# A change to a kernel

A Trainium2 kernel in raw Bass. Each change is traced through the code before it is run; then its result is given, and at the end why.

## The inputs

From the reference program:

~~~python
D_MODEL = 1024
BATCH = 1
SEQ = 256
DEPTH = 2
HEAD_DIM = 64
HEADS_PER_GROUP = 8
DILATION_GROUPS = ((128, 1), (512, 4), (2048, 16))
N_GROUPS = len(DILATION_GROUPS)
N_ATTN_HEADS = N_GROUPS * HEADS_PER_GROUP
QKV_WIDTH = N_ATTN_HEADS * HEAD_DIM
ATTN_OUT = HEADS_PER_GROUP * HEAD_DIM
CONV_WIDTH = D_MODEL
CONV_K = 3
D_FF = ((8 * D_MODEL // 3) + 127) // 128 * 128
IN_WIDTH = 3 * QKV_WIDTH + 3 * CONV_WIDTH + 2 * D_MODEL
NUM_BUCKETS = 32
MAX_DISTANCE = 2048
BLOCK = 128
N_SUB = 3
EPS = 1e-6
NEG_INF = -1e30
DEPTH_2 = 1
CHUNK = 64
N_HEADS = 16
N_KV_HEADS = 4
WINDOW = 128
WINDOW_CHUNKS = WINDOW // CHUNK
N_BUCKETS = 32
MAX_DISTANCE_2 = 128
LRU_WIDTH = D_MODEL
LRU_BLOCKS = 16
LRU_BLOCK = LRU_WIDTH // LRU_BLOCKS
CONV_WIDTH_2 = 4
LRU_C = 8.0
D_FF_2 = 2816
RMS_EPS = 1e-6
Q_W = N_HEADS * HEAD_DIM
KV_W = N_KV_HEADS * HEAD_DIM
IN_W = Q_W + 2 * KV_W + 2 * LRU_WIDTH
N_BRANCHES = 2
NEG_INF_2 = -1e30
_drawn_inputs = setup_inputs
def setup_inputs(seed=0):
    out = dict(first_inputs(seed))
    for name, value in second_inputs(seed + 1).items():
        if name != "x":
            out[name + "_2"] = value
    return out
def setup_inputs(seed=0):
    import zlib
    import numpy as np
    out = dict(_drawn_inputs(seed))
    spreads = {}
    factors = {'rg_a_b_2': 4.374, 'attn_sinks_2': 8.0, 'ffn2_post_g_2': 3.552}
    for name, (base, spread) in spreads.items():
        noise = np.random.default_rng([zlib.crc32(name.encode()), seed]).standard_normal(out[name].shape)
        drawn = base * np.exp(spread * noise) if base else spread * noise
        out[name] = __import__('jax').numpy.asarray(drawn.astype(out[name].dtype))
    for name, factor in factors.items():
        out[name] = (out[name] * factor).astype(out[name].dtype)
    return out
~~~

## The kernel

This version passes the check below. Parts that the changes do not touch are left out, as marked.

~~~python
import itertools
import math
from contextlib import ExitStack
import concourse.bass as bass
from concourse import mybir
F32 = mybir.dt.float32
F32R = mybir.dt.float32r
ALU = mybir.AluOpType
ACT = mybir.ActivationFunctionType
AX = mybir.AxisListType.X
P = 128
T = 256
D = 1024
KC = D // P
FF = 2816
UC = 256
# ... lines 17 to 22 left out
ADA_UNITS = 3 * D // UC
# ... lines 24 to 26 left out
NORMS = len(STAGES)
PAIRS = 8
# ... lines 29 to 34 stand in the diff
V_ADA = 0
V_NORM = 72
# ... lines 37 to 42 left out
V_BA = 344
V_BX = 352
# ... lines 45 to 77 left out
SLOT, PREV, RAW_FULL = slot_tables()
# ... lines 79 to 105 left out
def stat_events():
# ... lines 107 to 116 left out
    return {e: i for i, e in enumerate(ev)}
STAT = stat_events()
# ... lines 119 to 125 stand in the diff
        return "act", sum(by_act(*q) for q in tiles) + j + 1
    return "dve", sum(4 - by_act(*q) for q in tiles) + j - by_act(Aq, t) + 1
# ... lines 128 to 132 left out
def build(nc, a, out):
    ctx = ExitStack()
    with ctx:
        def sb(name, shape, dt=F32, where=None):
            return (where or ctx).enter_context(nc.sbuf_tensor(name, shape, dt))
        def sem(name):
            return ctx.enter_context(nc.semaphore(name))
        scr1 = nc.dram_tensor("bias_lines_1", (COPIES, 41 * 256), F32, kind="Internal").ap()
        scr2 = nc.dram_tensor("bias_lines_2", (16, 384), F32, kind="Internal").ap()
        scr_x = nc.dram_tensor("rows_in_order", (T, D), F32, kind="Internal").ap()
        scr_v = nc.dram_tensor("values_in_order", (T, UC), F32, kind="Internal").ap()
        raw = sb("raw", [P, 4, 2048])
        with ExitStack() as r:
            early = sb("early", [P, 6, 2048], F32, r)
        hi = sb("hi", [P, 3, 2048], F32R)
# ... lines 148 to 150 left out
        nl, nh = nn[:, 0, :, :], nn[:, 1, :, :]
        acc = sb("acc", [P, 3 * D])
        cH = sb("cH", [P, KC, T], F32R)
        cL = sb("cL", [P, KC, T], F32R)
        gate_b = sb("gate_b", [P, D])
        f1 = sb("f1", [P, 512])
        f2 = sb("f2", [P, 512])
        f3 = sb("f3", [P, 512])
        oH1 = sb("oH1", [P, 4, T], F32R)
# ... lines 160 to 166 stand in the diff
        z8 = sb("z8", [P, KC])
        rstd = sb("rstd", [P, len(STAT)])
# ... lines 169 to 178 left out
            S = sb("S", [P, 2, 768], F32, r)
# ... lines 180 to 183 left out
        with ExitStack() as r:
# ... lines 185 to 187 left out
            modt = sb("modt", [P, 16], F32, r)
            nsc = sb("nsc", [P, KC], F32, r)
# ... lines 190 to 220 left out
        with ExitStack() as r:
            xn_a = sb("xn_a", [P, D], F32, r)
# ... lines 223 to 229 stand in the diff
        xc, gl, ra, ig, lt, lw = (acc[:, i * 512:(i + 1) * 512] for i in range(6))
        S2 = S[:, :, 0:2 * 257]
        B2 = B[:, :, 0:2 * 257].rearrange("p r (g n) -> p r g n", g=2)
        def gate_home2(kind, j):
            return f2 if kind == "gc" else f3 if j % 2 else f1
# ... lines 235 to 251 left out
        def parts_of(n):
            c = SLOT[n]
            return (hi[:, c, :], lo[:, c, :]) if c < 3 else (w3[:, 0, :], w3[:, 1, :])
        hs = f3[:, :].rearrange("p (t f) -> p t f", t=2)
        sg = f1[:, :].rearrange("p (t f) -> p t f", t=2)
        PA = ctx.enter_context(nc.psum_tensor("PA", [P, 1024], F32))
        PB = ctx.enter_context(nc.psum_tensor("PB", [P, 1024], F32))
        PC = ctx.enter_context(nc.psum_tensor("PC", [P, 2048], F32))
# ... lines 260 to 265 stand in the diff
        PT = PB[:, 0:768]
        PT1 = PB[:, :].rearrange("p (e b q) -> p b e q", e=2, b=8)
# ... lines 268 to 275 stand in the diff
        def pair(i):
            return PB if i % 2 else PA
        def turned(i):
            return pair(i)[:, :].rearrange("p (t x) -> p t x", t=2)[:, :, 0:UC].rearrange("p t (f q) -> p t f q", f=2)
        def by_tile(h):
            return h.rearrange("p f (t q) -> p t f q", t=2)
# ... lines 282 to 288 stand in the diff
        sil_done, h32_done, hT_done = sem("sil_done"), sem("h32_done"), sem("hT_done")
        hH_done, hL_done = sem("hH_done"), sem("hL_done")
        x_in, x_done, sq_done, std_done = sem("x_in"), sem("x_done"), sem("sq_done"), sem("std_done")
        xn_done, tn_done, ua_done, ud_done = sem("xn_done"), sem("tn_done"), sem("ua_done"), sem("ud_done")
        nh_done, nl_done = sem("nh_done"), sem("nl_done")
        rs_done = sem("rs_done")
        gc_done = sem("gc_done")
        mod_done, mods_rdy = sem("mod_done"), sem("mods_rdy")
# ... lines 297 to 311 left out
        const_done, rowsT, vec_done, cs_done = sem("const_done"), sem("rowsT"), sem("vec_done"), sem("cs_done")
# ... lines 313 to 321 left out
        ada_v = a["ada_w"].rearrange("l (k p) f -> l p k f", p=P)
# ... lines 323 to 361 left out
        def in_order(v, Aq, t):
            return v[..., t::2] if Aq == 7 else v[..., t * P:(t + 1) * P]
# ... lines 364 to 369 left out
        @block.sync
        def _(sp):
# ... lines 372 to 385 stand in the diff
                p, u = unit
                n = ada_no(p, u)
                src = ada_v[p // 3][:, :, (p % 3) * 3 * D + u * UC:(p % 3) * 3 * D + (u + 1) * UC]
                if n in TWICE:
                    if n == TWICE[0]:
                        sp.wait_ge(lines_out, LINES_OUT)
                    else:
                        sp.wait_ge(ada_used, TWICE[0] + 1)
# ... lines 394 to 400 stand in the diff
            def ffn(s, g_v, u_v, d_v):
                b = BASE[s]
                mid, end = ffn_ada(s)
                def up(i, kh):
# ... lines 405 to 410 stand in the diff
                up(1, 1)
                load(b + down_unit(0), d_v[0])
                for i in range(NG - 2):
                    up(i + 2, 0)
# ... lines 415 to 429 left out
            def mixer(s, l):
# ... lines 431 to 441 left out
                for n in range(12):
                    c = 3 * QKV + n % 3 * D + n // 3 * UC
                    load(b + 18 + n, win_v[l][:, :, c:c + UC])
                    if n + 12 in MIX_ADA:
                        load_ada(mix_ada(s)[MIX_ADA.index(n + 12) + 1])
# ... lines 447 to 454 stand in the diff
                ffn(3 * l + 2, wg_v[2 * l + 1], wu_v[2 * l + 1], wd_v[2 * l + 1])
            ffn(6, *[v[0] for v in ffn2_v[0]])
            for n, c in enumerate([5, 4, 0, 6, 1, 10, 7, 2, 11, 8, 3, 12, 9]):
                load(BASE[7] + n, win2_v[0][:, :, c * UC:(c + 1) * UC])
            load(BASE[7] + 13, wgate2_v[0][:, :, D:D + UC])
            load(BASE[7] + 14, win2_v[0][:, :, 13 * UC:14 * UC])
# ... lines 461 to 464 left out
            for t in range(2):
                for h in range(2):
                    sp.wait_ge(x_done, x_ready(8, t, h))
                    sp.dma_start(out[t * P:(t + 1) * P, h * 512:(h + 1) * 512], x[:, t, h * 512:(h + 1) * 512])\
                        .then_inc(out_full, 16)
            sp.wait_ge(out_full, 64)
        @block.gpsimd
        def _(gp):
            gp.memset(ident[:, :], 0.0).then_inc(const_done, 1)
            gp.memset(ones[:, :], 1.0).then_inc(const_done, 1)
            gp.memset(eps[:, 0:1], EPS).then_inc(const_done, 1)
            gp.memset(eps[:, 1:2], 4 * EPS).then_inc(const_done, 1)
            gp.memset(z8[:, :], 0.0).then_inc(const_done, 1)
            gp.memset(cpad[:, :, 0:4], 0.0).then_inc(const_done, 1)
            gp.wait_ge(const_done, 6)
            gp.memset(relt1[32:33, :], 1.0).then_inc(const_done, 1)
            gp.wait_ge(const_done, 7)
            gp.affine_select(out=ident[:, :], in_=ident[:, :], compare_op=ALU.not_equal, fill=1.0,
                             base=0, pattern=[[-1, P]], channel_multiplier=1).then_inc(const_done, 1)
            def load_gate(s):
                if s:
                    gp.wait_ge(x_done, x_ready(s - 1, 1, 1))
                if s < 6:
                    l, sub = divmod(s, 3)
                    src = a["ada_b"][l:l + 1, sub * 3 * D + 2 * D:sub * 3 * D + 3 * D]
                else:
                    src = a[("ffn1_post_g_2", "mix_post_g_2", "ffn2_post_g_2")[s - 6]]
                gp.dma_start(gate_b[:, :], src.to_broadcast([P, D])).then_inc(gb_full, 16)
            gp.wait_ge(hi_done, 2)
# ... lines 494 to 499 left out
            gp.dma_start(sinks[:, :], a["attn_sinks_2"].to_broadcast([P, 16])).then_inc(sink_full, 16)
            gp.wait_ge(lines_out, LINES_OUT)
            def load_bias(n, free):
                gp.wait_ge(*free)
                src = bass.AP(scr2.tensor, 2 * n * 384, [[1, P], [384, 2], [1, 256]])
                gp.dma_start(B2[:, n % 2, :, 1:257], src).then_inc(b_full[n % 2], 16)
# ... lines 506 to 556 left out
        def _(act):
            A = nc.scalar.activation
            def split(n):
                act.wait_ge(raw_full[n % 3], RAW_FULL[n])
                if PREV[n] >= 0:
                    act.wait_ge(unit_done, finished(PREV[n]))
                A(parts_of(n)[0], raw_of(n), ACT.Copy).then_inc(hi_done, 1)
            def after(n):
                act.wait_ge(unit_done, finished(n))
            def ones_wide():
                A(ones_w[:, :], ident[:, :], ACT.Identity, scale=0.0, bias=1.0).then_inc(ones_rdy, 1)
            def gate_high(p):
                act.wait_ge(ada_used, ada_no(p, 11) + 1)
                A(gate_hi, acc[:, 2 * D:3 * D], ACT.Copy).then_inc(gate_h, 1)
            sums = itertools.count(1)
            def row_first(e, source, ready, k):
# ... lines 573 to 576 left out
                A(rowsq[:, E, 2:3], rowsq[:, E, 0:1], ACT.Identity, scale=k / D,
                  bias=eps[:, (0 if k == 1.0 else 1):(1 if k == 1.0 else 2)]).then_inc(sq_done, 1)
# ... lines 579 to 594 left out
            def next_stats(s, t):
                norm_x(s + 1, t, lambda h: act.wait_ge(x_done, x_ready(s, t, h, True)))
            def half_of(t):
                return lambda h: x[:, t, h * 512:(h + 1) * 512]
            def norm_x(Aq, t, ready):
                row_std(("n", Aq, t), half_of(t), ready, 1.0)
            def apply(Aq, t, between=None):
                ub = norm_tiles(Aq)[1]
# ... lines 603 to 609 stand in the diff
                    return A(ub[:, c, :], PC[:, t * D + c * P:t * D + (c + 1) * P], ACT.Identity,
                             scale=gain[:, c:c + 1], bias=(z8 if shift is None else shift)[:, c:c + 1])
                def high(j):
                    who, count = evicted(Aq, t, j)
                    act.wait_ge(ua_done if who == "act" else ud_done, count)
                    A(in_order(nh[:, 2 * j:2 * j + 2, :], Aq, t), ub[:, 2 * j:2 * j + 2, :], ACT.Copy)\
                        .then_inc(nh_done, 1)
                evict(0)
                evict(1).then_inc(ua_done, 1)
                evict(2)
                high(0)
                evict(3).then_inc(ua_done, 1)
                if by_act(Aq, t) == 4:
                    act.wait_ge(tn_done, 4 * Aq + 2 * t + 2)
                    evict(4)
                high(1)
                if between is not None:
                    between()
                if by_act(Aq, t) == 4:
                    evict(5).then_inc(ua_done, 1)
                    evict(6)
                high(2)
# ... lines 632 to 637 stand in the diff
                    for t in range(2):
                        next_stats(s, t)
                        if t == 0:
                            act.wait_ge(mod_rowed, Aq)
                            A(acc[:, 0:512], MOD_ROWS, ACT.Copy).then_inc(mod_copied, 1)
# ... lines 643 to 733 left out
            def exps(s):
                act.wait_ge(lg_done, AT2 + s + 1)
                for e in range(2):
                    i = A(logits2(s)[:, e, :], logits2(s)[:, e, :], ACT.Exp,
                          bias=negm[:, s % 4, e:e + 1], accum_out=ssum[:, s % 4, e:e + 1])
                i.then_inc(ex_done, 1)
            def pair_weights_out(l, n):
# ... lines 741 to 743 left out
                A(pT1[:, :].rearrange("p (b e q) -> p b e q", b=8, e=2), PT1, ACT.Copy).then_inc(pt_done, 1)
# ... lines 745 to 750 left out
            def chunk_high(n, c, oH):
                act.wait_ge(av_done, 2 * n + 2)
                A(oH[:, c, :], OB, ACT.Copy).then_inc(oh_done, 1)
            def tail(s, at, units, banks, to_gate, gbias, mH, m32, n0, *per_chunk):
                b = BASE[s] + at
                for n, (kind, j) in enumerate(units):
# ... lines 757 to 764 left out
                    if kind in ("ga", "gc"):
                        dst = to_gate(kind, j)
                        if gbias is None:
                            A(dst[:, :], banks[n], ACT.Tanh, scale=0.5).then_inc(sg_done, 1)
# ... lines 769 to 774 left out
                    elif kind == "yc":
                        act.wait_ge(m32_done, n0 + j + 1)
                        A(mH[:, 2 * j:2 * j + 2, :].rearrange("p c t -> p (c t)"), m32[:, :], ACT.Copy,
                          scale=0.5).then_inc(mH_done, 1)
                    if last:
                        split(b + n + 4)
                    elif kind != "yc":
                        split(b + n + 3)
                A(spare[:, :], eps[:, 0:1], ACT.Sqrt)
            def mixer_behind(s):
                def behind():
                    split(BASE[s] + 2)
# ... lines 787 to 792 stand in the diff
            A(cs[:, :], PA[:, 512:512 + KC], ACT.Silu).then_inc(cs_done, 1)
            act.dma_start(rows[0:72, 0, :], a["ada_b"][0].rearrange("(r f) -> r f", f=P)).then_inc(in_full, 16)
# ... lines 795 to 799 left out
            for n, name in enumerate(("ffn1_pre_g_2", "ffn1_post_g_2", "mix_pre_g_2", "mix_post_g_2",
# ... lines 801 to 803 left out
            act.dma_start(rows[48:80, 2, :], a["conv_w_2"].rearrange("l s (r f) -> (l s r) f", f=P)).then_inc(in_full, 16)
            for n, name in enumerate(("conv_b_2", "rg_a_b_2", "rg_x_b_2", "lru_lambda_2")):
# ... lines 806 to 820 stand in the diff
            A(lamk[:, 1, :], lamk[:, 0, :], ACT.Exp, scale=-1.0).then_inc(lam_a, 1)
            act.wait_ge(lam_a, 2)
# ... lines 823 to 830 stand in the diff
                b = BASE[s]
                for n in range(6):
# ... lines 833 to 839 left out
                for n in range(12):
                    after(b + 6 + n)
                    A((k1 if n % 2 else q1)[:, n // 2 * 2:n // 2 * 2 + 2, :],
                      both[n % 3].rearrange("p (c e t) -> p c e t", c=2, e=2)[:, :, 1, :], ACT.Copy).then_inc(qa_done, 1)
# ... lines 844 to 850 left out
                for j in range(4):
# ... lines 852 to 858 left out
                    A(f1[:, :], prod[0], ACT.Copy).then_inc(cv_act, 1)
                    split(c + 3)
                    after(c + 1)
                    A(f2[:, :], prod[1], ACT.Copy).then_inc(cv_act, 1)
# ... lines 863 to 916 left out
            def recurrent_gates(j):
# ... lines 918 to 920 left out
                for m in range(2):
                    c = 2 * j + m
                    A(ra[:, m * T:(m + 1) * T], RA[:, m * T:(m + 1) * T], ACT.Tanh, scale=0.5,
                      bias=vec[:, V_BA + c:V_BA + c + 1])
                    g = A(ig[:, m * T:(m + 1) * T], RX[:, m * T:(m + 1) * T], ACT.Tanh, scale=0.5,
                          bias=vec[:, V_BX + c:V_BX + c + 1])
# ... lines 927 to 941 left out
            for hu in range(2 * len(SPREAD)):
                c, u = chunk_of(hu), hu // 2 - 1
                j, i = divmod(hu - 2, 6)
                if i == 4 and 0 <= j < 4:
# ... lines 946 to 948 left out
                    A(gl, prod[(1, 0, 1, 0)[j]], ACT.Copy).then_inc(gc_done, 1)
# ... lines 950 to 986 left out
        def _(dve):
            V = nc.vector
            def split(n):
                dve.wait_ge(hi_done, n + 1)
                h, l = parts_of(n)
                V.tensor_tensor(l, raw_of(n), h.bitcast(F32), ALU.subtract).then_inc(lo_done, 1)
# ... lines 993 to 999 stand in the diff
                else:
# ... lines 1001 to 1003 left out
            def gate_low(p):
                dve.wait_ge(gate_h, p + 1)
                V.tensor_tensor(gate_lo, acc[:, 2 * D:3 * D], gate_hi.bitcast(F32), ALU.subtract).then_inc(gate_l, 1)
            def ada_unit(col, w, done):
                o = acc[:, col:col + UC]
                V.tensor_scalar(o, w[:, 0, :], cs[:, 0:1], None, ALU.mult)
                for k in range(1, KC):
                    dve.drain()
                    i = V.scalar_tensor_tensor(o, w[:, k, :], cs[:, k:k + 1], o, ALU.mult, ALU.add)
                i.then_inc(done, 1)
            def ada(unit):
# ... lines 1015 to 1017 left out
                if n in TWICE:
                    dve.wait_ge(ada_full2, (TWICE.index(n) + 1) * 16)
                    ada_unit(unit[1] * UC, ada_b, ada_used)
                else:
                    dve.wait_ge(raw_full[3], ada_full(n) * 16)
# ... lines 1023 to 1041 stand in the diff
                V.tensor_tensor(gate_b[:, 0:512], PB[:, 0:512], gate_b[:, 0:512], ALU.add)
                V.tensor_tensor(gate_b[:, 512:1024], PB[:, 512:1024], gate_b[:, 512:1024], ALU.add)\
                    .then_inc(gate_rdy, 1)
            def recip(e):
# ... lines 1046 to 1050 left out
                dve.drain()
                return rstd[:, E:E + 1]
            def normed(Aq, t):
                xn = norm_tiles(Aq)[0]
                rs = recip(("n", Aq, t))
                if t:
                    dve.wait_ge(tn_done, 4 * Aq + 2)
                elif Aq == 1:
                    dve.wait_ge(lines_out, LINES_OUT)
                for h in range(2):
                    V.tensor_scalar(xn[:, h * 512:(h + 1) * 512], x[:, t, h * 512:(h + 1) * 512], rs, None, ALU.mult)\
                        .then_inc(xn_done, 1)
            def apply(Aq, t):
                ub = norm_tiles(Aq)[1]
                gain, shift = gains(Aq)
                dve.wait_ge(tn_done, 4 * Aq + 2 * t + 2)
                for c in range(4, KC):
                    src = PC[:, t * D + c * P:t * D + (c + 1) * P]
                    if shift is None:
                        i = V.tensor_scalar(ub[:, c, :], src, gain[:, c:c + 1], None, ALU.mult)
                    else:
                        i = V.tensor_scalar(ub[:, c, :], src, gain[:, c:c + 1], shift[:, c:c + 1], ALU.mult, ALU.add)
                    if c % 2:
                        i.then_inc(ud_done, 1)
                        lows(Aq, t, (c // 2 - 2,))
                dve.drain()
                lows(Aq, t, (2, 3))
            def lows(Aq, t, pairs):
                ub = norm_tiles(Aq)[1]
                for j in pairs:
                    dve.wait_ge(nh_done, Aq * 8 + t * 4 + j + 1)
                    V.tensor_tensor(in_order(nl[:, 2 * j:2 * j + 2, :], Aq, t), ub[:, 2 * j:2 * j + 2, :],
                                    in_order(nh[:, 2 * j:2 * j + 2, :], Aq, t).bitcast(F32), ALU.subtract)\
                        .then_inc(nl_done, 1)
            def add_gated(s, t, halves=(0, 1)):
                for h in halves:
                    xh = x[:, t, h * 512:(h + 1) * 512]
                    d_ready(dve, s, t, h)
                    dve.drain()
                    V.tensor_tensor(f1[:, :], PC[:, t * D + h * 512:t * D + (h + 1) * 512],
                                    gate_b[:, h * 512:(h + 1) * 512], ALU.mult)
                    dve.drain()
                    V.scalar_tensor_tensor(xh, f1[:, :], 1.0 if STAGES[s] == "mix1" else 0.5, xh,
                                           ALU.mult, ALU.add).then_inc(x_done, 1)
# ... lines 1095 to 1263 left out
            def pair_logits(l, n):
# ... lines 1265 to 1276 left out
                dve.drain()
                V.reduce_max(negm[:, n % 4, :], S1[:, :].rearrange("p (i k) -> p i k", i=2), AX, negate=True)\
                    .then_inc(lg_done, 1)
            def pair_normalise(l, n):
                dve.wait_ge(ex_done, l * PAIRS + n + 1)
                V.reciprocal(rinv[:, :], ssum[:, n % 4, :])
                dve.drain()
# ... lines 1284 to 1291 left out
            def tail(s, at, units, banks, to_gate, mH, mL, m32, ya, wide, n0, sg0, ada_, *per_chunk):
                sgn = sg0
                b = BASE[s] + at
                for n, (kind, j) in enumerate(units):
# ... lines 1296 to 1310 left out
                    else:
                        dve.wait_ge(sg_done, sgn)
                        V.scalar_tensor_tensor(m32[:, :], to_gate("gc", j)[:, :], 1.0, banks[n], ALU.add, ALU.mult)
                        dve.drain()
# ... lines 1315 to 1319 left out
                        V.scalar_tensor_tensor(mL[:, 2 * j:2 * j + 2, :].rearrange("p c t -> p (c t)"), m32[:, :], 0.5,
                                               mH[:, 2 * j:2 * j + 2, :].rearrange("p c t -> p (c t)").bitcast(F32),
                                               ALU.mult, ALU.subtract).then_inc(mL_done, 1)
                        dve.wait_ge(mL_done, n0 + j + 1)
# ... lines 1324 to 1350 stand in the diff
                V.memset(lines[0:8, 0:5, 0:127], NEG)
                dve.wait_ge(lines_mm, 1)
                V.tensor_copy(lines[0:8, 0, 127:255], PC[0:8, 512 + 128:512 + 384:2])
                V.tensor_copy(lines[0:8, 1:4, 127:255],
                              PC[0:8, 0:1536].rearrange("p (g n) -> p g n", g=3)[:, :, 127:383:2])
                V.tensor_copy(lines[0:8, 4, 127:255], PC[0:8, 512 + 126:512 + 382:2])
                V.tensor_copy(lines[0:16, 5, :], PC[0:16, 1536:1920])
                dve.drain().then_inc(lines_sb, 1)
                dve.wait_ge(lam_a, 4)
                V.tensor_scalar(lamk[:, 4, :], lamk[:, 1, :], 1.0, None, ALU.add)
                dve.drain()
                V.tensor_scalar(lamk[:, 5, :], lamk[:, 4, :], -1.0, None, ALU.add)
                dve.drain()
                V.tensor_tensor(lamk[:, 5, :], lamk[:, 1, :], lamk[:, 5, :], ALU.subtract)
                V.reciprocal(lamk[:, 0, :], lamk[:, 4, :])
                dve.drain()
                V.tensor_tensor(lamk[:, 5, :], lamk[:, 5, :], lamk[:, 0, :], ALU.mult)
                V.tensor_tensor(lamk[:, 2, :], lamk[:, 2, :], lamk[:, 3, :], ALU.add)
                dve.drain()
                V.tensor_tensor(lamk[:, 2, :], lamk[:, 2, :], lamk[:, 5, :], ALU.add)
                dve.drain()
# ... lines 1372 to 1374 left out
                dve.drain()
            def mixer(s, l):
                b = BASE[s]
                V.tensor_copy(cwl[:, :], vec[:, l * 24 + V_CONV:l * 24 + V_CONV + 24])
                for n in range(18):
                    if n == 12:
                        gates_in(s)
                    if n >= 6:
                        dve.wait_ge(qa_done, l * 12 + n - 5)
                        o = (k1 if n % 2 else q1)[:, (n - 6) // 2 * 2:(n - 6) // 2 * 2 + 2, :]
                        V.tensor_tensor(o, both[n % 3].rearrange("p (c e t) -> p c e t", c=2, e=2)[:, :, 0, :], o,
                                        ALU.add).then_inc(qk_done, 1)
# ... lines 1387 to 1393 left out
                def conv(j, taps):
                    for tap in taps:
                        if tap:
                            dve.drain()
# ... lines 1398 to 1447 left out
            def ffn_change(s, late, behind):
                def early():
# ... lines 1450 to 1514 left out
            def taps2(j, taps):
                for tap in taps:
                    dve.drain()
# ... lines 1518 to 1523 left out
            for hu in range(2 * len(SPREAD)):
# ... lines 1525 to 1537 left out
                if i == 4 and 1 <= j < 4:
                    lru(j - 1, 3)
                    dve.drain()
# ... lines 1541 to 1556 left out
        def _(pe):
            MM = nc.tensor.matmul
            def arrive(n):
                pe.wait_ge(lo_done, n + 1)
            def mm3(o, n, c0, w, xh, xl, first, last):
                wh, wl = parts_of(n)
                MM(o, wh[:, c0:c0 + w], xl, start=first, stop=False, skip_group_check=True)
                MM(o, wl[:, c0:c0 + w], xh, start=False, stop=False, skip_group_check=True)
                return MM(o, wh[:, c0:c0 + w], xh, start=False, stop=last, skip_group_check=True)
            def tok3(o, n, c0, w, xh, xl, first, last):
                wh, wl = parts_of(n)
                MM(o, xl, wh[:, c0:c0 + w], start=first, stop=False, skip_group_check=True)
# ... lines 1569 to 1575 stand in the diff
                for kk in range(nk):
                    i = mm3(o[:, m * T:(m + 1) * T], n, kk * cw + m * P, P, xh[:, kk, :], xl[:, kk, :],
                            kk == 0, kk == nk - 1)
                return i
            def unit(n, o, xh, xl, nk=KC, cw=UC):
# ... lines 1581 to 1584 left out
            def unit_both(n, o):
                arrive(n)
                wh, wl = parts_of(n)
                for m in range(2):
                    for kk in range(KC):
# ... lines 1590 to 1592 left out
                        i = MM(o[:, m * 512:m * 512 + T], wl[:, c], nh[:, kk, :], start=False, stop=kk == KC - 1,
                               skip_group_check=True)
# ... lines 1595 to 1613 left out
            def mod_rows(p):
                pe.wait_ge(ada_used, ada_no(p, 7) + 1)
# ... lines 1616 to 1620 left out
            def mod_turn(p):
# ... lines 1622 to 1624 left out
                i.then_inc(mod_done, 1)
# ... lines 1626 to 1633 left out
            def turn_x(Aq, t):
                bare = Aq - 1 in BARE
                src = x[:, t, :] if bare else norm_tiles(Aq)[0]
                for h in range(2):
                    if bare:
                        pe.wait_ge(x_done, x_ready(Aq - 1, t, h, True))
                    else:
                        pe.wait_ge(xn_done, 4 * Aq + 2 * t + h + 1 - (4 if Aq > 6 else 0))
                    for c in range(4 * h, 4 * h + 4):
                        i = nc.tensor.transpose(PC[:, t * D + c * P:t * D + (c + 1) * P], src[:, c * P:(c + 1) * P],
                                                ident[:, :])
                    i.then_inc(tn_done, 1)
            def ffn(s, fo, first=None):
# ... lines 1647 to 1652 stand in the diff
                    elif kh:
                        m.then_inc(gu0_done, 1)
# ... lines 1655 to 1659 left out
                def down(i, t, h):
# ... lines 1661 to 1663 left out
                    for f in range(2):
                        m = tok3(PC[:, t * D + h * 512:t * D + (h + 1) * 512], n, f * D + h * 512, 512,
                                 tile_of(hid(cH, i), f, t), tile_of(hid(cL, i), f, t), i == 0 and f == 0, i == NG - 1 and f == 1)
                    if (t, h) == (1, 1):
# ... lines 1668 to 1677 stand in the diff
                    if i == 7 and s < 6:
                        pe.wait_ge(gate_rdy, s + 1)
                    up(i, 0, 0)
                    up(i, 0, 1)
# ... lines 1682 to 1783 left out
            def tail(s, at, units, banks, oH, oL, wide_, first_units, nka, taken, first_yc=None):
                for n, (kind, j) in enumerate(units):
# ... lines 1786 to 1790 left out
                    elif kind == "ya" and wide_:
                        arrive(k)
                        for m in range(4):
                            for kk in range(nka):
                                if m == 0 and kk in (0, nka - 1):
                                    pe.wait_ge(ol_done, taken - (1 if kk == 0 else 0))
# ... lines 1797 to 1806 left out
            def out_proj(s, mH, mL, n0):
                b = BASE[s] + UNITS[STAGES[s]] - 4
                def part(j, t):
                    arrive(b + j)
                    pe.wait_ge(mL_done, n0 + j + 1)
                    for h in range(2):
                        for kk in range(2):
                            m = tok3(PC[:, t * D + h * 512:t * D + (h + 1) * 512], b + j, kk * D + h * 512, 512,
                                     tile_of(mH, 2 * j + kk, t), tile_of(mL, 2 * j + kk, t),
                                     j == 0 and kk == 0, j == 3 and kk == 1)
                        if j == 3 and (t, h) != (1, 1):
                            m.then_inc(d_done, 1)
                    if t:
                        m.then_inc(unit_done, 1)
# ... lines 1821 to 1832 left out
            pe.wait_ge(const_done, 8)
            pe.wait_ge(c_full, 16)
            MM(PA[:, 512:512 + KC], crow[:, :], ident[0:KC, 0:KC], start=True, stop=True).then_inc(c_turned, 1)
            pe.wait_ge(cs_done, 1)
            def rows_turned():
                pe.wait_ge(in_full, 18 * 16)
# ... lines 1839 to 1866 stand in the diff
                    MM(PC[0:8, n * 512:n * 512 + 384], relt1[:, g * 8:(g + 1) * 8], oneh1[:, g * 384:(g + 1) * 384],
                       start=True, stop=True)
                MM(PC[0:16, 1536:1920], relt2[:, :], oneh2[:, :], start=True, stop=True).then_inc(lines_mm, 1)
            def mixer(s, l):
# ... lines 1871 to 1893 left out
                for j in range(4):
                    c = b + 18 + 3 * j
                    for u in range(3):
# ... lines 1897 to 1912 left out
                        half(c + u, prod[u], 1, nh, nl).then_inc(unit_done, 1)
                def last_turn(k, o):
# ... lines 1915 to 1918 left out
                    half(k, o, 1, nh, nl).then_inc(unit_done, 1)
# ... lines 1920 to 2043 left out
~~~

## The check

Each version is built for the chip and then run in the instruction-level simulator with its race detector on. The run must end, and the outputs must be finite and agree with the reference within bounds. A version can fail by a data race, a semaphore race, a deadlock, NaN or inf, wrong values, a read of memory that it has not written, or a refusal by the build. The simulator fills memory that was never written with NaN and refuses most reads of bytes that still belong to an earlier tile. The race detector takes semaphore waits and drains, with what follows from them, as order. Queue order serves between TensorE's matmuls and transposes, except in the row-tile case below; on another engine it does not order a compute instruction's write after an earlier compute instruction's read, whatever the distance. It also counts as data races, when nothing orders them, two engines on one PSUM bank and 32-partition quadrant, reads included; two matmuls from different row tiles of one tiling mode into one bank and quadrant; and two Pool instructions in which different Q7 cores both read or both write the same 16 partitions, the cores being counted from each operand's start partition. A wait on an engine's compute instruction covers its earlier compute instructions. Most reads of SBUF or PSUM bytes last written under another tensor's name are refused, padding included.

## Change 1, to the kernel above

~~~diff
--- before.py
+++ after.py
@@ -29,6 +29,7 @@
 COPIES = 16
 LINES_OUT = 16 * (COPIES + 1)
 AT2 = 2 * PAIRS
+FIRST_ADA = (0, 1, 4, 5, 2, 3, 6, 7)
 SPREAD = ("c", "q", "g", "c", "q", "g", "c", "q", "g", "c", "ga", "g", "gc", "ga")
 CONV_AT = (2, 8, 14, 20)
 TAIL_AT1, TAIL_AT2 = 30, 14
@@ -119,7 +120,11 @@
 def squared(s, t, h):
     return 3 * STAT[("p", s, t)] + (3 if h else 1)
 def by_act(Aq, t):
+    if Aq == 0:
+        return 4 - 4 * t
     return 4 if t == 0 and Aq <= 7 else 2
+def ready_no(Aq, t, j):
+    return Aq * 8 + (t * 4 + j if Aq else j // 2 * 4 + t * 2 + j % 2) + 1
 def evicted(Aq, t, j):
     tiles = [(q, u) for q in range(Aq) for u in range(2)] + [(Aq, u) for u in range(t)]
     if j < by_act(Aq, t):
@@ -160,7 +165,7 @@
         oL1 = sb("oL1", [P, 4, T], F32R)
         ident = sb("ident", [P, P])
         small = sb("small", [P, 8])
-        ones, spare, eps, rinv = small[:, 0:1], small[:, 1:2], small[:, 2:4], small[:, 4:6]
+        ones, spare, eps, rinv, halves2 = small[:, 0:1], small[:, 1:2], small[:, 2:4], small[:, 4:6], small[:, 6:8]
         vec = sb("vec", [P, 384])
         cs = sb("cs", [P, KC])
         cwl = sb("cwl", [P, 24])
@@ -223,7 +228,7 @@
             ub_a = sb("ub_a", [P, KC, P], F32, r)
             ada_b = sb("ada_second", [P, 2 * D], F32, r)
             final_b = sb("final_b", [P, D], F32, r)
-            sb("pad_b", [P, D], F32, r)
+            ub_first = sb("ub_first", [P, KC, P], F32, r)
             xn_b = sb("xn_b", [P, D], F32, r)
             ub_b = sb("ub_b", [P, KC, P], F32, r)
         ada_b = ada_b[:, :].rearrange("p (k f) -> p k f", k=KC)
@@ -260,6 +265,8 @@
         prod = [PA[:, 0:512], PA[:, 512:1024], PC[:, 1536:2048]]
         both = [PA[:, :], PC[:, 0:1024], PC[:, 1024:2048]]
         MOD = PB[:, 512:528]
+        ADA_ROWS = PB[:, 0:512]
+        cs_wide = f1[:, 0:KC * 32].rearrange("p (k m) -> p k m", k=KC)
         MOD_ROWS = PB[:, 512:1024]
         MOD_COLS = PB[:, 0:512]
         SC = PC[:, 0:1024]
@@ -268,8 +275,8 @@
         OB = PC[:, 1024:1280]
         RA = PB[:, 512:1024]
         RX = PC[:, 1536:2048]
-        def first_ada(u):
-            home = raw[:, u, :] if u < 4 else early[:, (1, 2, 4, 5)[u - 4], :]
+        def first_ada(n):
+            home = raw[:, n, :] if n < 4 else early[:, (1, 2, 4, 5)[n - 4], :]
             return home.rearrange("p (k f) -> p k f", k=KC)
         gate_hi = oH1[:, :, :].rearrange("p c t -> p (c t)")
         gate_lo = oL1[:, :, :].rearrange("p c t -> p (c t)")
@@ -282,7 +289,8 @@
         raw_full = [sem(f"raw_full{i}") for i in range(4)]
         ada_full2 = sem("ada_full2")
         ada_in = [sem(f"ada_in{i}") for i in range(4)]
-        ada_d, ada_p, ada_used = sem("ada_d"), sem("ada_p"), sem("ada_used")
+        ada_p, ada_cp, ada_used = sem("ada_p"), sem("ada_cp"), sem("ada_used")
+        wide_rdy, raw_half, first_high = sem("wide_rdy"), sem("raw_half"), sem("first_high")
         first_low = sem("first_low")
         hi_done, lo_done, unit_done = sem("hi_done"), sem("lo_done"), sem("unit_done")
         gu0_done, d_done = sem("gu0_done"), sem("d_done")
@@ -372,14 +380,22 @@
             def load(n, *srcs):
                 if n >= 3:
                     sp.wait_ge(lo_done, n - 2)
-                elif n == 1:
-                    sp.wait_ge(ada_p, 1)
                 else:
-                    sp.wait_ge(ada_d, n // 2 + 1)
+                    sp.wait_ge(ada_p, n + 1)
                 dst = raw[:, n % 3, :].rearrange("p (k f) -> p k f", k=srcs[0].shape[1])
                 w = srcs[0].shape[2]
+                if n == 1:
+                    for g, src in enumerate(srcs):
+                        sp.dma_start(dst[:, 0:2, g * w:(g + 1) * w], src[:, 0:2, :]).then_inc(raw_half, 16)
+                    for g, src in enumerate(srcs):
+                        sp.dma_start(dst[:, 2:4, g * w:(g + 1) * w], src[:, 2:4, :]).then_inc(raw_full[1], 16)
+                    return
                 for g, src in enumerate(srcs):
                     sp.dma_start(dst[:, :, g * w:(g + 1) * w], src).then_inc(raw_full[n % 3], 16)
+            def first_load(n):
+                u = FIRST_ADA[n]
+                sp.dma_start(first_ada(n), ada_v[0][:, :, u * UC:(u + 1) * UC])\
+                    .then_inc(raw_full[n] if n < 4 else ada_in[n - 4], 16)
             def load_ada(unit):
                 if unit is None:
                     return
@@ -394,7 +410,7 @@
                     sp.dma_start(ada_b, src).then_inc(ada_full2, 16)
                     return
                 if n == 0:
-                    sp.wait_ge(ada_p, 2)
+                    sp.wait_ge(ada_p, 4)
                 else:
                     sp.wait_ge(ada_used, n - 1 if n - 1 in TWICE else n)
                 sp.dma_start(raw[:, 3, :].rearrange("p (k f) -> p k f", k=KC), src).then_inc(raw_full[3], 16)
@@ -405,6 +421,9 @@
                     rows_, c = slice(4 * kh, 4 * kh + 4), slice(i * UC, (i + 1) * UC)
                     load(b + up_unit(i, kh), g_v[:, rows_, c], u_v[:, rows_, c])
                 up(0, 0)
+                if s == 0:
+                    for n in range(4, 8):
+                        first_load(n)
                 up(0, 1)
                 load_ada(mid[1])
                 up(1, 0)
@@ -447,8 +466,8 @@
                 tail(s, TAIL_AT1, TAIL1,
                      {"ga": (win_v[l], 3 * QKV + 4 * D, UC), "ya": (wao_v[l], 0, 512),
                       "gc": (win_v[l], 3 * QKV + 3 * D, UC), "yc": (wco_v[l], 0, UC)}, wo_v[l], s + 1)
-            for u in range(8):
-                sp.dma_start(first_ada(u), ada_v[0][:, :, u * UC:(u + 1) * UC])                    .then_inc(raw_full[u] if u < 4 else ada_in[u - 4], 16)
+            for n in range(4):
+                first_load(n)
             for l in range(DEPTH):
                 ffn(3 * l, wg_v[2 * l], wu_v[2 * l], wd_v[2 * l])
                 mixer(3 * l + 1, l)
@@ -603,7 +622,7 @@
                 gain, shift = gains(Aq)
                 act.wait_ge(tn_done, 4 * Aq + 2 * t + 1)
                 if Aq < 6 and t == 0:
-                    act.wait_ge(mods_rdy, Aq + 1)
+                    act.wait_ge(mods_rdy, Aq + 2)
                 if t:
                     act.wait_ge(nl_done, Aq * 8 + 4)
                 def evict(c):
@@ -632,6 +651,15 @@
                 if by_act(Aq, t) == 4:
                     evict(7).then_inc(ua_done, 1)
                 high(3)
+            def first_evict(c):
+                i = A(ub_b[:, c, :], PC[:, c * P:(c + 1) * P], ACT.Identity, scale=nsc[:, c:c + 1], bias=modt[:, c:c + 1])
+                if c % 2:
+                    i.then_inc(ua_done, 1)
+            def first_highs(t, pairs):
+                for j in pairs:
+                    act.wait_ge(ud_done if t else ua_done, j + 1)
+                    A(in_order(nh[:, 2 * j:2 * j + 2, :], 0, t), (ub_first if t else ub_b)[:, 2 * j:2 * j + 2, :], ACT.Copy)\
+                        .then_inc(nh_done, 1)
             def change(s, between, behind):
                 Aq = s + 1
                 if s < 5:
@@ -787,6 +815,7 @@
                     A(spare[:, :], eps[:, 0:1], ACT.Silu)
                 return behind
             act.dma_start(crow[:, :], a["c"].rearrange("l (r f) -> (l r) f", f=P)).then_inc(c_full, 16)
+            act.dma_start(x[:, :, :], a["x"].rearrange("b (p e) d -> (b p) e d", e=2)).then_inc(x_in, 16)
             act.wait_ge(const_done, 6)
             A(spare[:, :], eps[:, 0:1], ACT.Silu)
             act.wait_ge(c_turned, 1)
@@ -806,15 +835,14 @@
                 act.dma_start(rows[80 + 8 * n:88 + 8 * n, 2, :], a[name].rearrange("l (r f) -> (l r) f", f=P))\
                     .then_inc(in_full, 16)
             act.dma_start(rows[112:128, 2, :], a["b_gate_2"].rearrange("l (r f) -> (l r) f", f=P)).then_inc(in_full, 16)
+            act.wait_ge(const_done, 8)
+            ones_wide()
+            for t in range(2):
+                norm_x(0, t, lambda h: act.wait_ge(x_in, 16))
             act.dma_start(oneh1[:, :], a["onehot_1"]).then_inc(rel_full, 16)
             act.dma_start(oneh2[:, :], a["onehot_2"]).then_inc(rel_full, 16)
             act.dma_start(relt1[0:32, :], a["rel_bias"]).then_inc(rel_full, 16)
             act.dma_start(relt2[:, :], a["rel_bias_2"]).then_inc(rel_full, 16)
-            act.dma_start(x[:, :, :], a["x"].rearrange("b (p e) d -> (b p) e d", e=2)).then_inc(x_in, 16)
-            act.wait_ge(const_done, 8)
-            ones_wide()
-            for t in range(2):
-                norm_x(0, t, lambda h: act.wait_ge(x_in, 16))
             act.wait_ge(vec_done, 1)
             A(lamk[:, 0, :], vec[:, V_LAM:V_LAM + KC], ACT.Abs).then_inc(lam_a, 1)
             act.wait_ge(lam_a, 1)
@@ -823,8 +851,28 @@
             A(lamk[:, 2, :], lamk[:, 1, :], ACT.Ln, bias=1.0).then_inc(lam_a, 1)
             A(lamk[:, 3, :], vec[:, V_LAM:V_LAM + KC], ACT.Relu, scale=-1.0).then_inc(lam_a, 1)
             split(0)
-            apply(0, 0, lambda: split(1))
-            apply(0, 1)
+            act.wait_ge(tn_done, 1)
+            act.wait_ge(mods_rdy, 1)
+            first_evict(0)
+            first_evict(1)
+            first_highs(0, (0,))
+            first_evict(2)
+            first_evict(3)
+            first_highs(0, (1,))
+            first_highs(1, (0, 1))
+            act.wait_ge(tn_done, 2)
+            act.wait_ge(mods_rdy, 2)
+            first_evict(4)
+            first_evict(5)
+            first_highs(0, (2,))
+            act.wait_ge(raw_half, 32)
+            A(hi[:, SLOT[1], 0:1024], raw[:, 1, 0:1024], ACT.Copy).then_inc(first_high, 1)
+            first_evict(6)
+            first_evict(7)
+            first_highs(0, (3,))
+            act.wait_ge(raw_full[1], RAW_FULL[1])
+            A(hi[:, SLOT[1], 1024:2048], raw[:, 1, 1024:2048], ACT.Copy).then_inc(hi_done, 1)
+            first_highs(1, (2, 3))
             A(spare[:, :], eps[:, 0:1], ACT.Silu)
             split(2)
             def mixer(s, l):
@@ -993,7 +1041,10 @@
             def low_part(n, half):
                 h, l = parts_of(n)
                 c = slice(half * 1024, (half + 1) * 1024)
-                dve.wait_ge(hi_done, n + 1)
+                if n == 1 and half == 0:
+                    dve.wait_ge(first_high, 1)
+                else:
+                    dve.wait_ge(hi_done, n + 1)
                 i = V.tensor_tensor(l[:, c], raw[:, n % 3, c], h[:, c].bitcast(F32), ALU.subtract)
                 if half:
                     i.then_inc(lo_done, 1)
@@ -1023,19 +1074,38 @@
                     ada_unit(unit[1] * UC, raw[:, 3, :].rearrange("p (k f) -> p k f", k=KC), ada_used)
             def mods(p):
                 l, s = divmod(p, 3)
-                dve.wait_ge(mod_done, p + 1)
+                dve.wait_ge(mod_done, p + 2)
                 bias = vec[:, l * 128 + s * 24:l * 128 + s * 24 + 16]
-                if p == 0:
-                    V.tensor_tensor(modt[:, :], MOD, bias, ALU.add)
-                else:
-                    V.tensor_tensor(modt[:, :].rearrange("p (q c) -> p q c", q=4),
-                                    MOD_COLS.rearrange("p (c q z) -> p q c z", c=4, q=4)[:, :, :, 0],
-                                    bias.rearrange("p (q c) -> p q c", q=4), ALU.add)
+                V.tensor_tensor(modt[:, :].rearrange("p (q c) -> p q c", q=4),
+                                MOD_COLS.rearrange("p (c q z) -> p q c z", c=4, q=4)[:, :, :, 0],
+                                bias.rearrange("p (q c) -> p q c", q=4), ALU.add)
                 dve.drain()
                 g = V_NORM + l * 24 + s * 8
                 V.scalar_tensor_tensor(nsc[:, :], modt[:, 8:16], 1.0, vec[:, g:g + KC], ALU.add, ALU.mult)\
                     .then_inc(mods_rdy, 1)
                 dve.drain()
+            def first_mods(h):
+                def part(v):
+                    return v.rearrange("p (q c) -> p q c", q=2)[:, :, 4 * h:4 * h + 4]
+                dve.wait_ge(mod_done, h + 1)
+                V.tensor_tensor(part(modt[:, :]), part(MOD), part(vec[:, 0:16]), ALU.add)
+                dve.drain()
+                g = V_NORM + 4 * h
+                V.scalar_tensor_tensor(nsc[:, 4 * h:4 * h + 4], modt[:, 8 + 4 * h:12 + 4 * h], 1.0, vec[:, g:g + 4],
+                                       ALU.add, ALU.mult).then_inc(mods_rdy, 1)
+                dve.drain()
+            def first_evict(c):
+                i = V.tensor_scalar(ub_first[:, c, :], PC[:, D + c * P:D + (c + 1) * P], nsc[:, c:c + 1], modt[:, c:c + 1],
+                                    ALU.mult, ALU.add)
+                if c % 2:
+                    i.then_inc(ud_done, 1)
+            def first_lows(t, j):
+                dve.wait_ge(nh_done, ready_no(0, t, j))
+                V.tensor_tensor(in_order(nl[:, 2 * j:2 * j + 2, :], 0, t), (ub_first if t else ub_b)[:, 2 * j:2 * j + 2, :],
+                                in_order(nh[:, 2 * j:2 * j + 2, :], 0, t).bitcast(F32), ALU.subtract).then_inc(nl_done, 1)
+            def ada_copy(n):
+                dve.wait_ge(ada_p, n + 1)
+                V.tensor_copy(acc[:, n * P:(n + 1) * P], ADA_ROWS[:, n % 4 * P:(n % 4 + 1) * P]).then_inc(ada_cp, 1)
             def gates_in(p):
                 dve.wait_ge(gate_mm, p + 1)
                 dve.wait_ge(gb_full, (p + 1) * 16)
@@ -1324,27 +1394,44 @@
                     if kind != "yc":
                         split(b + n + 3)
                 split(b + len(units) + 3)
+            dve.wait_ge(const_done, 8)
+            V.tensor_tensor(halves2, ident[:, 0:33:32], ident[:, 64:97:32], ALU.add)
             dve.wait_ge(cs_done, 1)
-            for n, u in enumerate((0, 2, 4, 5, 7)):
-                if n == 2:
-                    dve.wait_ge(rowsT, 1)
-                    V.tensor_copy(vec[:, :], PA[:, 0:384]).then_inc(vec_done, 1)
-                if n == 3:
-                    normed(0, 0)
-                dve.wait_ge(raw_full[u] if u < 4 else ada_in[u - 4], 16)
-                ada_unit(u * UC, first_ada(u), ada_d)
+            V.tensor_copy(cs_wide, cs[:, :].unsqueeze(2).to_broadcast([P, KC, 32])).then_inc(wide_rdy, 1)
+            ada_copy(0)
+            ada_copy(1)
+            normed(0, 0)
             normed(0, 1)
-            mods(0)
+            dve.wait_ge(rowsT, 1)
+            V.tensor_copy(vec[:, :], PA[:, 0:384]).then_inc(vec_done, 1)
+            ada_copy(2)
+            ada_copy(3)
+            first_mods(0)
+            dve.wait_ge(tn_done, 3)
+            for c in range(4):
+                first_evict(c)
             low_part(0, 0)
-            lows(0, 0, (0,))
+            first_lows(0, 0)
             low_part(0, 1)
-            lows(0, 0, (1,))
+            first_lows(0, 1)
+            dve.drain()
+            first_lows(1, 0)
+            first_lows(1, 1)
+            for n in range(4, 8):
+                ada_copy(n)
+            first_mods(1)
+            dve.wait_ge(tn_done, 4)
+            first_evict(4)
+            first_evict(5)
+            first_lows(0, 2)
             low_part(1, 0)
-            lows(0, 0, (2,))
+            first_evict(6)
+            first_evict(7)
+            first_lows(0, 3)
             low_part(1, 1)
-            lows(0, 0, (3,))
             dve.drain()
-            apply(0, 1)
+            first_lows(1, 2)
+            first_lows(1, 3)
             split(2)
             def small_terms():
                 V.memset(cpad[:, :, 132:133], 0.0)
@@ -1569,7 +1656,7 @@
                 MM(o, xh, wl[:, c0:c0 + w], start=False, stop=False, skip_group_check=True)
                 return MM(o, xh, wh[:, c0:c0 + w], start=False, stop=last, skip_group_check=True)
             def need(Aq, t, k):
-                pe.wait_ge(nl_done, Aq * 8 + t * 4 + k // 2 + 1)
+                pe.wait_ge(nl_done, ready_no(Aq, t, k // 2))
             def tile_of(v, k, t):
                 return v[:, k, t * P:(t + 1) * P]
             def half(n, o, m, xh, xl, nk=KC, cw=UC):
@@ -1647,6 +1734,8 @@
                 b = BASE[s]
                 def up(i, kh, t, Aq=None, mid=None):
                     n = b + up_unit(i, kh)
+                    if n == 0 and t == 0:
+                        pe.wait_ge(vec_done, 1)
                     m = wide(n, pair(i)[:, t * 512:(t + 1) * 512], kh, t, kh == 0, kh == 1, Aq, mid)
                     if t:
                         m.then_inc(unit_done, 1)
@@ -1668,10 +1757,21 @@
                         m.then_inc(unit_done, 1)
                     elif i == NG - 1:
                         m.then_inc(d_done, 1)
-                up(0, 0, 0, s)
-                up(0, 1, 0, s, (lambda: turn_x(s, 1)) if s else None)
-                up(0, 0, 1, s)
-                up(0, 1, 1, s)
+                if s:
+                    up(0, 0, 0, s)
+                    up(0, 1, 0, s, lambda: turn_x(s, 1))
+                    up(0, 0, 1, s)
+                    up(0, 1, 1, s)
+                else:
+                    up(0, 0, 0, s)
+                    ada_rows(4)
+                    up(0, 0, 1, s)
+                    for n in range(5, 8):
+                        ada_rows(n)
+                        ada_turn(n - 1)
+                    ada_turn(7)
+                    up(0, 1, 0, s)
+                    up(0, 1, 1, s)
                 if first is not None:
                     first()
                 for i in range(1, NG):
@@ -1839,28 +1939,35 @@
                 for r in range(3):
                     i = nc.tensor.transpose(PA[:, r * P:(r + 1) * P], rows[:, r, :], ident[:, :])
                 i.then_inc(rowsT, 1)
-            def ada_cols_of(u):
-                w = first_ada(u)
-                pe.wait_ge(raw_full[u] if u < 4 else ada_in[u - 4], 16)
-                for f in range(2):
-                    for k in range(KC):
-                        i = MM(MOD[:, 2 * u + f:2 * u + f + 1], w[:, k, f * P:(f + 1) * P], cs[:, k:k + 1],
-                               start=k == 0, stop=k == KC - 1, skip_group_check=True)
+            def ada_rows(n):
+                w = first_ada(n)
+                pe.wait_ge(raw_full[n] if n < 4 else ada_in[n - 4], 16)
+                if n >= 4:
+                    pe.wait_ge(ada_cp, n - 3)
+                for k in range(4):
+                    for q in range(4):
+                        f, kk = q % 2, q // 2 * 4 + k
+                        i = MM(ADA_ROWS[32 * q:32 * q + 32, n % 4 * P:(n % 4 + 1) * P], cs_wide[:, kk, :],
+                               w[:, kk, f * P:(f + 1) * P], start=k == 0, stop=k == 3, skip_group_check=True)
                 i.then_inc(ada_p, 1)
-            for n, u in enumerate((0, 2, 4, 5, 7)):
-                if n == 0:
-                    ada_cols_of(1)
-                    rows_turned()
-                if n == 1:
-                    ada_cols_of(3)
-                if n == 3:
-                    turn_x(0, 0)
-                    ada_cols_of(6)
-                pe.wait_ge(ada_d, n + 1)
-                for c in (2 * u, 2 * u + 1):
-                    i = MM(MOD[:, c:c + 1], acc[:, c * P:(c + 1) * P], ones[:, 0:1], start=True, stop=True)
-            i.then_inc(mod_done, 1)
+            def ada_turn(n):
+                pe.wait_ge(ada_cp, n + 1)
+                u = FIRST_ADA[n]
+                i = MM(MOD[:, 2 * u:2 * u + 2], acc[:, n * P:(n + 1) * P], halves2, start=True, stop=True, skip_group_check=True)
+                if n % 4 == 3:
+                    i.then_inc(mod_done, 1)
+            pe.wait_ge(wide_rdy, 1)
+            ada_rows(0)
+            ada_rows(1)
+            ada_turn(0)
+            turn_x(0, 0)
+            ada_turn(1)
             turn_x(0, 1)
+            rows_turned()
+            ada_rows(2)
+            ada_rows(3)
+            ada_turn(2)
+            ada_turn(3)
             def bias_lines():
                 pe.wait_ge(rel_full, 4 * 16)
                 for n, g in enumerate((1, 0, 2)):
~~~

### Trace

1. The hunks in order.
 - Tables: `FIRST_ADA`; `by_act(0, t)` becomes 4 and 0; `ready_no` gives the order of `nh_done`/`nl_done` for stage 0.
 - Tiles: `halves2` in `small[:, 6:8]`, `ub_first` in place of `pad_b`, `ADA_ROWS` = `PB[:, 0:512]`, `cs_wide` in `f1`; `first_ada` is indexed by order.
 - Semaphores: `ada_d` goes; `ada_cp`, `wide_rdy`, `raw_half`, `first_high` come.
 - SP: load 1 is halved, loads 0 to 2 wait on `ada_p`, and first loads 4 to 7 follow `up(0, 0)`.
 - ACT: `x` loads earlier; stage 0 is unrolled with `first_evict` and `first_highs`; `mods_rdy` is shifted by one.
 - DVE: `ada_unit` for stage 0 gives way to `ada_copy`, `first_mods`, `first_evict`, `first_lows`.
 - PE: `ada_rows`, `ada_turn`, a `vec_done` wait, and a new order in `ffn(0)`.

2. `by_act` and counts. For t=0 ACT evicts c = 0..7 and increments `ua_done` at odd c, four in all; for t=1 DVE increments `ud_done` four times. With `by_act(0,0)=4` and `by_act(0,1)=0`, `evicted` sums 4 ACT pairs and 4 DVE pairs for Aq=0. These agree.

3. `ready_no(0, t, j)`. Formula `j // 2 * 4 + t * 2 + j % 2 + 1` gives (0,0)=1, (0,1)=2, (1,0)=3, (1,1)=4, (0,2)=5, (0,3)=6, (1,2)=7, (1,3)=8. ACT issues `first_highs` as t0 j0, t0 j1, t1 j0 and j1, t0 j2, t0 j3, t1 j2 and j3. DVE issues `first_lows` in that order too. Both sequences match the numbers.

4. `halves2`. Does the turned sum pick the right partitions? `ada_rows` puts quadrant q on f = `q % 2` and K chunks `q // 2 * 4 + k`. Thus partitions 0 and 64 hold the two halves of f=0, and 32 and 96 those of f=1. `ident[:, 0:33:32]` takes columns 0 and 32, `ident[:, 64:97:32]` columns 64 and 96; their sum has ones at (0, 64) and (32, 96). `MOD[:, 2u:2u+2]` then receives f=0 and f=1. Each partition of a quadrant holds the same sum, because `cs_wide` repeats `cs` 32 times. The values are right. `ident` is ready by `const_done` 8, and PE reaches `halves2` through `wide_rdy`, a later DVE increment.

5. Accumulation flags in `ada_rows`. Four column tiles write four quadrants of one bank with k outermost. The Trainium skill's page on PSUM says that a starting matmul clears bits per bank and quadrant, so each quadrant has one open group at a time. Group n finishes before group n+1 starts. The sums hold. All four use 128 rows, so there are no different row tiles.

6. Deadlock trace. SP: first loads 0..3 have no wait; load 0 waits `ada_p` 1; load 1 waits `ada_p` 2; load 2 waits `ada_p` 3, and all of these come from the four early `ada_rows`. DVE: copies 0 and 1, both `normed`, `vec`, copies 2 and 3, `first_mods(0)`. PE `ada_turn(0)` needs `ada_cp` 1 and `turn_x(0,0)` needs `xn_done`, both given. `normed(0,1)` waits `tn_done` 2, which `turn_x(0,0)` gives before `ada_turn(1)`. ACT `first_highs(1, (0,1))` waits `ud_done` 2, given by DVE evictions before `low_part(0, 0)`. `ada_rows(4)` comes after `up(0,0,0)`, which needs `nl_done` 2; `up(0,0,1)` needs 4, and DVE gives both before `ada_copy(4)`. `mods_rdy` 2 follows `mod_done` 2 from `ada_turn(7)`. No cycle appears in the printed lines.

7. Load 1 in halves. `raw_half` reaches 32 with two sources, matching `act.wait_ge(raw_half, 32)`; `first_high` 1 guards DVE's first half, `hi_done` 2 the second. The value `RAW_FULL[1]` is computed in lines left out; the second half still adds two increments of 16 as the whole load did, so the total is unchanged.

8. PSUM layout. `PA` and `PB` hold 1024 fp32 each, two 2 KiB banks; `PC` 2048, four banks; eight in all, so each begins on a bank. `ADA_ROWS = PB[:, 0:512]` is exactly one bank, and `MOD = PB[:, 512:528]` is in the next. The four slots `n % 4 * P` are columns 0, 128, 256 and 384 of the same bank, over all four quadrants.

9. `ADA_ROWS` writer against reader. PE issues
 `ada_rows(0)`
 `ada_rows(1)`
 and inside only `pe.wait_ge(raw_full[n] ...)` stands for n < 4; `if n >= 4: pe.wait_ge(ada_cp, n - 3)` does not apply. DVE issues `dve.wait_ge(ada_p, n + 1)` and then `V.tensor_copy(acc[...], ADA_ROWS[:, n % 4 * P:...])`. For n=0, DVE starts at `ada_p` = 1, the completion of `ada_rows(0)`. PE may then be inside `ada_rows(1)`, 16 matmuls into columns 128..255 on partitions 0..127. Does anything order copy 0 with those matmuls? The first PE wait on `ada_cp` is in `ada_turn(0)`, after `ada_rows(1)`. DVE's wait is for 1, not 2. Nothing orders them. The columns differ, but the bank and all four quadrants are the same. The skill's PSUM page states that a TensorE write and a VectorE read collide on bank × quadrant even at disjoint columns.

10. The same pattern elsewhere. `ada_rows(2)`, `ada_rows(3)` run back to back while `ada_copy(2)` needs only `ada_p` 3. Later `ada_rows(5)` waits `ada_cp` 2 while `ada_copy(4)` waits `ada_p` 5, and `ada_rows(6)` follows `ada_turn(4)` at `ada_cp` 5, so copy 5 is also open. Four pairs overlap without order.

11. Other banks. `first_mods(0)` reads `MOD` after `ada_turn(3)`; the next `MOD` write, `ada_turn(4)`, waits `ada_cp` 5, an increment behind `first_mods` and its drains on DVE. That closes. ACT reads `PC[:, 0:1024]` and DVE `PC[:, 1024:2048]`, with `tn_done` 1 to 4 releasing one bank each; disjoint. `up(0,0,0)` writes `PA` bank 0 after `vec_done`; this closes too.

12. Weighing. The arithmetic, counts and queue orders come out consistent, and no printed operand looks illegal. The unordered pair is `ada_copy(0)` against the matmuls of `ada_rows(1)` in one bank, present on every schedule as a missing order and met very early. The forecast is a PSUM bank race reported by the detector.

Verdict before the run: it fails with a data race (chance of passing: 6 in 100).

### Result

The version failed with a data race.

~~~text
PsumBankConflict: PSUM bank conflict (core 0): DVE READ(PB) and the earlier PE WRITE(PB) both use PSUM bank 2, partitions 0-31, and nothing orders them: the earlier instruction is PE instruction #26 and engine DVE is only synchronized with PE instructions through #17.
Prior Instruction I-7375 :  PE Matmult out=[dt.float32@PB_set+128:[[1024, 32], [1, 128]]] in=[dt.float32@raw_set+2560:[[8192, 128], [1, 128]], dt.float32@f1_set+64:[[512, 128], [1, 32]]] start_tensor_calc=False stop_tensor_calc=False tile_size=(128, 32) tile_position=(0, 0) 
Current Instruction I-3784 : DVE TensorCopy wait:S[ada_p]>=1 out=[dt.float32@acc_set:[[3072, 128], [1, 128]]] in=[dt.float32@PB_set:[[1024, 128], [1, 128]]]  update:S[ada_cp]++1
~~~

## Trying a fix

Steps 9 and 10 found it: PE #26 is the ninth matmul of `ada_rows(1)` (PB+128, f1+64), DVE's `ada_p` 1 reaches only #17, the end of `ada_rows(0)`. Copy 6 against `ada_rows(7)` is open too. Rows and copies must alternate in pairs, ordered both ways.

~~~diff
--- before.py
+++ after.py
@@ -1105,5 +1105,5 @@
                                 in_order(nh[:, 2 * j:2 * j + 2, :], 0, t).bitcast(F32), ALU.subtract).then_inc(nl_done, 1)
             def ada_copy(n):
-                dve.wait_ge(ada_p, n + 1)
+                dve.wait_ge(ada_p, n // 2 * 2 + 2)
                 V.tensor_copy(acc[:, n * P:(n + 1) * P], ADA_ROWS[:, n % 4 * P:(n % 4 + 1) * P]).then_inc(ada_cp, 1)
             def gates_in(p):
@@ -1944,5 +1944,5 @@
                 pe.wait_ge(raw_full[n] if n < 4 else ada_in[n - 4], 16)
                 if n >= 4:
-                    pe.wait_ge(ada_cp, n - 3)
+                    pe.wait_ge(ada_cp, n // 2 * 2)
                 for k in range(4):
                     for q in range(4):
~~~

Copies 2m and 2m+1 now start after both row groups; rows 2 follow `ada_turn(1)` at `ada_cp` 2, rows 4 and 6 wait for 4 and 6. No turn stands between the rows of a pair and needs its copy, so no cycle: `ada_turn(4)` follows `ada_rows(5)`, `ada_turn(6)` follows `ada_rows(7)`. The remaining risk is a hidden second fault, such as another use of `f1` in left-out lines. Chance of passing: 77 in 100.

The patched version passed the check.

The run confirms that pairing the row groups and the copies ends the race, and it shows no second fault, in `f1` or elsewhere; the patched version was not run on a chip. It is a cure: every copy is ordered against the row groups on both sides. It gives up copying an even group while the next is computed. "must alternate in pairs" is too strong: `ada_rows(n)` waiting for copy n - 1 each time would order them too.

## Why change 1 failed

The deciding rule, in the check's terms and the Trainium skill's page on PSUM, goes by bank and 32-partition quadrant, so disjoint columns do not help. Before the change these lines were protected: the stage 0 products went into `MOD` in the other bank of `PB`, and DVE read it only after `mod_done`, behind the last of them.

A chip would be harmed when the two overlap: the same page gives `PSUM_COLLISION`, status 1004 and wrong data for a TensorE write against a VectorE read at disjoint columns.

The trace in hindsight. The forecast was right, and step 9 decided it with the very pair in the message. Step 10 is false in "Four pairs overlap without order": there are five, copies 0, 2, 4, 5 and 6 against rows 1, 3, 5, 6 and 7. `ada_rows(7)` follows `ada_turn(5)`, which waits only for `ada_cp` 6, while copy 6 is the seventh. The first run stopped at the first pair; the patched version orders all five, but no run tested the other four alone. Step 7 rested in part on the left-out computation of `RAW_FULL`. The patched version leaves the halved load and the `ready_no` order unchanged, so the check accepts both.

To carry over. When results share one PSUM bank in column slots, check that each VectorE or ScalarE access is ordered against every matmul into the same bank and 32-partition quadrant, before it and after it, not just against those into its own columns.
